# A change to a kernel

A Trainium2 kernel in Tile. Each change is traced through the code before it is run; then its result is given, and at the end why.

## The inputs

From the reference program:

~~~python
D_MODEL = 1024
BATCH = 1
SEQ = 256
DEPTH = 2
DEC_BATCH = 1
DEC_SEQ = 32
PAST_LEN = 128
CHUNK = 64
N_META = 16
QBLOCK = 128
MLA_HEADS = 4
MLA_Q_LORA = 256
MLA_KV_LORA = 128
MLA_NOPE = 64
MLA_ROPE = 32
MLA_V = 64
ROPE_THETA = 10000.0
SB_HEADS = 4
SB_DH = 64
DIFF_HEADS = 4
DIFF_DQK = 32
DIFF_DV = 64
DSA_HEADS = 4
DSA_DH = 64
IDX_HEADS = 8
IDX_DIM = 32
DSA_TOPK = 256
N_BRANCH = 4
BR_W = 256
D_FF = 4 * D_MODEL
T5_BUCKETS = 32
T5_MAX_DIST = 128
LN_EPS = 1e-5
RMS_EPS = 1e-6
NEG_INF = -1e30
DN_ALPHA = (2 * DEPTH) ** 0.25
DN_BETA = (8 * DEPTH) ** -0.25
IN_SIZES = (MLA_Q_LORA, MLA_KV_LORA, MLA_ROPE,
            SB_HEADS * SB_DH, SB_HEADS * SB_DH, SB_HEADS * SB_DH,
            DIFF_HEADS * 2 * DIFF_DQK, DIFF_HEADS * 2 * DIFF_DQK, DIFF_HEADS * DIFF_DV,
            DSA_HEADS * DSA_DH, DSA_HEADS * DSA_DH, DSA_HEADS * DSA_DH,
            IDX_HEADS * IDX_DIM, IDX_DIM, IDX_HEADS,
            N_BRANCH * D_MODEL)
D_IN = int(sum(IN_SIZES))
~~~

The reference program's inputs, by name, type and shape:

~~~text
x_prompt: float32 [1, 256, 1024]
x_sample: float32 [1, 32, 1024]
cache_mla_kv: float32 [2, 1, 128, 128]
cache_mla_pe: float32 [2, 1, 128, 32]
cache_sb_k: float32 [2, 1, 128, 4, 64]
cache_sb_v: float32 [2, 1, 128, 4, 64]
cache_diff_k: float32 [2, 1, 128, 4, 2, 32]
cache_diff_v: float32 [2, 1, 128, 4, 64]
cache_dsa_k: float32 [2, 1, 128, 4, 64]
cache_dsa_v: float32 [2, 1, 128, 4, 64]
cache_dsa_kidx: float32 [2, 1, 128, 32]
meta: float32 [16, 1024]
ln_in_g: float32 [1024]
ln_in_b: float32 [1024]
w_in: float32 [2, 1024, 7112]
mla_qnorm_g: float32 [2, 256]
mla_w_uq: float32 [2, 256, 384]
mla_kvnorm_g: float32 [2, 128]
mla_w_uk: float32 [2, 128, 4, 64]
mla_w_uv: float32 [2, 128, 4, 64]
diff_lambda: float32 [2, 4, 32]
diff_subln_g: float32 [2, 64]
rel_bias: float32 [32, 8]
w_br: float32 [2, 4, 256, 1024]
w_out: float32 [2, 1024, 1024]
ln1_g: float32 [2, 1024]
ln1_b: float32 [2, 1024]
w_ff1: float32 [2, 1024, 4096]
b_ff1: float32 [2, 4096]
w_ff2: float32 [2, 4096, 1024]
b_ff2: float32 [2, 1024]
ln2_g: float32 [2, 1024]
ln2_b: float32 [2, 1024]
~~~

## The kernel

This version passes the check below. Parts that the changes do not touch are left out, as marked.

~~~python
import math
from contextlib import ExitStack
import numpy as np
import concourse.bass as bass
import concourse.tile as tile
from concourse import mybir
from concourse._compat import with_exitstack
F32 = mybir.dt.float32
F32R = mybir.dt.float32r
BF16 = mybir.dt.bfloat16
AF = mybir.ActivationFunctionType
OP = mybir.AluOpType
AX = mybir.AxisListType
PSUM = bass.MemoryType.PSUM
L = 2
# ... lines 16 to 18 left out
NM, NP, NS, NPAST = 16, 256, 32, 128
TP = NM + NP
T = TP + NS
KW = TP + NPAST + NS
ALPHA = (2 * L) ** 0.25
RMS_EPS, LN_EPS = 1e-6, 1e-5
NEG = -1e30
# ... lines 26 to 28 left out
CG = [(16 + 64 * c, 80 + 64 * c) for c in range(4)]
C_ID, C_DUP64, C_DUP32, C_BLK, C_TRI, C_CS, C_SEL = 0, 128, 256, 384, 512, 640, 944
C_N = C_SEL + 16
P_LN = 16
# ... lines 33 to 39 left out
OUTS = {'y': (D, T), 'ckv': (L, 128, T), 'kpe': (L, 32, T), 'sbk': (L, 256, T), 'sbv': (L, T, 256),
        'dfk': (L, 256, T), 'dfv': (L, T, 256), 'dsk': (L, 256, T), 'dsv': (L, T, 256), 'ki': (L, 32, T)}
@with_exitstack
def trunk(ctx: ExitStack, tc, I, O):
    nc = tc.nc
    PE, ACT, DVE, POOL, SP = nc.tensor, nc.scalar, nc.vector, nc.gpsimd, nc.sync
    ep = lambda *a, **k: ctx.enter_context(tc.tile_pool(*a, **k))
    cst = ep(name="cst", bufs=1)
# ... lines 48 to 51 left out
    ctx.enter_context(tc.manual_schedule(engines={mybir.EngineType.PE}))
    def bank(name):
        return ps.tile([128, 512], F32, name=name, tag="mm", bufs=4)
    def bank2(name):
        return ps.tile([128, 2, 512], F32, name=name, tag="at", bufs=2)
    def tbank(name):
        return ps.tile([128, 512], F32, name=name, tag="mm", bufs=4)
    def a_tile(shape, name, dt=F32):
        return sb.tile(shape, dt, name=name, tag="a", bufs=8)
# ... lines 61 to 64 left out
    def e_tile(shape, name, dt=F32):
        return sb.tile(shape, dt, name=name, tag="e", bufs=7)
    def s_tile(shape, name):
        return sb.tile(shape, F32, name=name, tag="s", bufs=20)
    def behind(inst, first):
        if first is not None:
            tc.add_manual_dep(inst.ins, first.ins.name, mybir.DependencyInfo(
                mybir.DependencyClass.NoSync, mybir.DependencyReason.DATA), reason="issue order")
        return inst
    vec = cst.tile([128, P_LN + L * P_N], F32, name="vec")
    ACT.preload_act_table_set("natural_log_exp_and_others")
    con = cst.tile([128, C_N], F32, name="con")
    rb = g_tile([32, RL + 8], "rb")
    negf = e_tile([128, 512], "negf")
# ... lines 79 to 84 left out
    ones = cst.tile([128, 128], F32, name="ones")
    trir = cst.tile([128, 128], F32R, name="trir")
    DVE.memset(ones, 1.0 / D)
    nones = cst.tile([128, 128], F32R, name="nones")
    DVE.tensor_scalar(nones, ones, -1.0 * D, None, op0=OP.mult)
    negb = cst.tile([128, 512], BF16, name="negb")
    identb = cst.tile([128, 128], BF16, name="identb")
    xh = cst.tile([128, KT, T + 2], F32R, name="xh")
# ... lines 93 to 101 stand in the diff
    bias_m = [cst.tile([128, NM], F32, name=f"bm{b}") for b in range(2)]
# ... lines 103 to 108 stand in the diff
            tab = g_tile([128, 2, RL], "tab")
            p = bank2("tabp")
            for j in range(2):
                for half in range(2):
                    h = 4 * b + 2 * j + half
                    PE.matmul(p[64 * half:64 * half + 64, j, :RL], rb[:, RL + h:RL + h + 1].to_broadcast([32, 64]),
                              rb[:, 0:RL], start=True, stop=True)
            ACT.activation(tab, p[:, :, :RL], AF.Copy)
            base = dscr.offset + b * 2 * 128 * (RP + 1)
            for half in range(2):
                SP.dma_start(bass.AP(tensor=dscr.tensor, offset=base + half * 64 * (RP + 1) + (64 if half == 0 else 0),
# ... lines 120 to 122 left out
            for c in (3, 2, 1, 0):
                q0, w = CG[c]
                SP.dma_start(bias_c[b][c], bass.AP(tensor=dscr.tensor, offset=base + 64 + 271 - q0,
                                                   ap=[[RP, 128], [128 * (RP + 1), 2], [1, w]]))
            for t, w, k in ((bias_s[b], NPAST + NS, 271 - NPAST), (bias_m[b], NM, 271)):
                for j in range(2):
                    SP.dma_start(t[64 * j:64 * j + 64], bass.AP(
# ... lines 130 to 136 left out
    class Step:
        def __init__(self, l, name, i, mm, after=None, now=False, pre=None, mid=None, lo=DVE, hold=False, lag=1, one=None):
            self.l, self.c, self.mm, self.after, self.now, self.pre, self.mid, self.lo, self.hold, self.lag, self.one, self.n = (
                l, BLK[name][0] + i, mm, after, now, pre, mid, lo, hold, 0 if now else lag, one, 0)
    def load(st):
        st.raw = wp.tile([128, 1024], F32, name="raw", tag="raw", bufs=3)
        SP.dma_start(st.raw, I['w'][st.l, st.c])
    def split(st):
        st.hi = wp.tile([128, 1024], F32R, name="whi", tag="whi", bufs=3)
        ACT.activation(st.hi, st.raw, AF.Copy)
        st.lo_t = wp.tile([128, 1024], F32R, name="wlo", tag="wlo", bufs=3)
        st.lo.tensor_tensor(st.lo_t, st.raw, st.hi.bitcast(F32), OP.subtract)
    def mm3(out, st, wcol, mh, ml, start, stop):
        PE.matmul(out, st.hi[:, wcol], mh, start=start, stop=False)
        PE.matmul(out, st.hi[:, wcol], ml, start=False, stop=False)
        PE.matmul(out, st.lo_t[:, wcol], mh, start=False, stop=stop)
    def rsqrt(v, n, out=None):
        y = out if out is not None else e_tile([128, T], "y")[:, :n]
        ACT.activation(y, v, AF.Ln)
        ACT.activation(y, y, AF.Exp, scale=-0.5)
        DVE.scalar_tensor_tensor(v, v, -0.5, y, op0=OP.mult, op1=OP.mult)
        DVE.tensor_tensor(v, v, y, OP.mult)
        rsqrt.last = DVE.scalar_tensor_tensor(y, v, 1.5, y, op0=OP.add, op1=OP.mult)
        return y
    class Norm:
# ... lines 162 to 165 left out
        def rk(self, kt):
            return self.r[kt // 4][:, kt % 4, self.c0:T]
        def part(self, kt, eng, operand=True):
            if operand:
                self.operand_of(kt)
            self.sums(kt, eng, eng)
        def operand_of(self, kt):
            c0, g, r = self.c0, vec[:, self.g + kt:self.g + kt + 1], self.rk(kt)
# ... lines 174 to 180 left out
        def sums(self, kt, e2, e1):
# ... lines 182 to 186 left out
            else:
                sq = e_tile([128, T], "sq")[:, self.c0:]
# ... lines 189 to 191 left out
        def stats(self):
            c0 = self.c0
            p = bank2("st")
            for i in range(2):
                PE.matmul(p[:, i, c0:T], ones, self.s[i][:, c0:], start=True, stop=True)
            self.mu, self.rs = (s[:, c0:] for s in self.s)
            ACT.activation(self.mu, p[:, 0, c0:T], AF.Copy)
            v = e_tile([128, T], "v")[:, c0:]
            DVE.tensor_tensor(v, self.mu, self.mu, OP.mult)
            self.first = DVE.scalar_tensor_tensor(v, p[:, 1, c0:T], LN_EPS, v, op0=OP.add, op1=OP.subtract)
            rsqrt(v, T - c0, out=self.rs)
            self.last = rsqrt.last
        def center(self, kt, eng):
            i = eng.tensor_tensor(self.rk(kt), self.rk(kt), self.mu, OP.subtract)
            if eng is DVE:
                behind(i, self.first if kt < 3 else self.last)
        def scale(self, kt, eng):
            eng.tensor_tensor(self.rk(kt), self.rk(kt), self.rs, OP.mult)
        def gain(self, kt):
            DVE.scalar_tensor_tensor(self.rk(kt), self.rk(kt), vec[:, self.g + kt:self.g + kt + 1], self.rs,
                                     op0=OP.mult, op1=OP.mult)
        def operand(self, kt):
# ... lines 214 to 217 left out
        def fold(self, p, a, scale=1.0, bias=None):
            c0 = self.c0
            gb = s_tile([128, 2], "gb")
            DVE.tensor_scalar(gb[:, 0:1], p[:, T:T + 1], -1.0, None, op0=OP.mult)
            if bias is None:
                DVE.tensor_scalar(gb[:, 1:2], p[:, T + 1:T + 2], scale, None, op0=OP.mult)
            else:
                DVE.tensor_tensor(gb[:, 1:2], p[:, T + 1:T + 2], bias, OP.add)
            u = e_tile([128, T], "u")
            behind(DVE.scalar_tensor_tensor(u[:, a:], self.mu[:, a - c0:], gb[:, 0:1], p[:, a:T],
                                            op0=OP.mult, op1=OP.add), self.last)
            return u, gb[:, 1:2]
    norm = [None]
    def layer(l):
        c0 = 0 if l == 0 else NM
        pv = P_LN + l * P_N
        pcol = lambda k: vec[:, pv + k:pv + k + 1]
        nm = norm[0]
        R = {}
# ... lines 237 to 241 left out
        def feat(name, i, after, width, fold=False, **k):
            box = {}
            def one(st, kt, k):
# ... lines 245 to 247 left out
                PE.matmul(box['p'][:, w], (st.lo_t if k == 2 else st.hi)[:, 128 * kt:128 * kt + 128],
                          (xl if k == 1 else xh)[:, kt, w], start=st.n == 0, stop=st.n == 3 * KT - 1)
                st.n += 1
            def mm(st, half):
                for kt in range(4 * half, 4 * half + 4):
                    for k in range(3):
                        one(st, kt, k)
            k['one'] = one
            return add(name, i, mm, lambda st: after(box['p']), **k)
        def q_after(dst, scale, nrm):
            def after(p):
                if nrm is None:
                    ACT.activation(dst()[:, c0:T], p[:, c0:T], AF.Copy, scale=scale)
                else:
                    u, b = nrm.fold(p, c0, scale)
                    DVE.tensor_tensor(u[:, c0:], u[:, c0:], nrm.rs[:, c0 - nrm.c0:], OP.mult)
                    ACT.activation(dst()[:, c0:T], u[:, c0:], AF.Identity, scale=scale, bias=b)
            return after
        def k_after(t, j, out_name, past):
            def after(p):
                k = t()
                ACT.activation(k[:, j, 0:TP], p[:, 0:TP], AF.Copy)
                DVE.tensor_copy(k[:, j, TP + NPAST:KW], p[:, TP:T])
                o = O[out_name][l].rearrange("(j p) t -> p j t", p=128)
                SP.dma_start(o[:, j, 0:TP], k[:, j, 0:TP])
                SP.dma_start(o[:, j, TP:T], k[:, j, TP + NPAST:KW])
            return after
        def v_steps(blk, key, **kw):
            def after(i):
                def f(p):
                    t = R[key, i] = sb.tile([128, T], F32, name="vf", tag="vf", bufs=2)
                    ACT.activation(t, p[:, 0:T], AF.Copy)
                    done.add((key, i))
                return f
            for i in range(2):
                feat(blk, i, after(i), 'k', **kw)
        def lane_v():
            for key, out_name, past in (('VC', 'dfv', 2), ('VD', 'dsv', 0), ('VB', 'sbv', 1)):
                for i in range(2):
# ... lines 287 to 305 stand in the diff
        hr = lambda h: slice(64 * (h % 2), 64 * (h % 2) + 64)
        def scores(g, qf, kf):
            p = bank2("sc")
            if g in ('s', 'm'):
                q0, k0, w = (TP, TP, NPAST + NS) if g == 's' else (0, 0, NM)
                for h in range(4):
                    PE.matmul(p[32 * h:32 * h + 32, 0, :w], qf(h, slice(q0, q0 + 32)), kf(h, slice(k0, k0 + w)),
                              start=True, stop=True)
                return p[:, 0:1, :w], w
            q0, w = CG[g]
            for j in range(2):
                for half in range(2):
                    h = 2 * j + half
                    PE.matmul(p[64 * half:64 * half + 64, j, :w], qf(h, slice(q0, q0 + 64)), kf(h, slice(0, w)),
                              start=True, stop=True)
            return p[:, :, :w], w
        def softmax(src, n, w):
# ... lines 323 to 325 left out
            e = e_tile([128, 2, w], "e")
            for j in range(n):
                ACT.activation(e[:, j], src[:, j], AF.Exp, bias=mx[:, j:j + 1], accum_out=sm[:, j:j + 1])
            rc = s_tile([128, 2], "rc")
            DVE.reciprocal(rc[:, :n], sm[:, :n])
            for j in range(n):
                DVE.tensor_scalar(e[:, j], e[:, j], rc[:, j:j + 1], None, op0=OP.mult)
            return e
        def put_pt(g, e, w):
            p = tbank("tp")
            def turn(c, j, k0, kn):
                off = 0 if kn > 64 or k0 == 0 else 64
                PE.transpose(p[0:off + kn, c:c + 128], e[:, j, k0 - off:k0 + kn], ident)
                return p[off:off + kn]
# ... lines 340 to 346 stand in the diff
                DVE.tensor_copy(PT0[0:16, :, 0:16], p[0:16, 0:128].rearrange("k (h q) -> k h q", h=4)[:, :, 0:16])
                return
            q0 = CG[g][0]
            tiles = [(PT0, 0, 0, min(w, 128))]
            if w > 128:
                tiles.append((PT1, 80, 128, min(w, 240) - 128))
            if w > 240:
                tiles.append((PT2, 208, 240, 32))
            for t in (tiles[:2], tiles[2:]):
                if t and t[0][0] is PT2:
                    yield
                    p = tbank("tp")
                rows = [[turn(256 * i + 128 * j, j, k0, kn) for j in range(2)][0]
                        for i, (_, _, k0, kn) in enumerate(t)]
                for i, (pt, qoff, k0, kn) in enumerate(t):
                    dst = pt[0:kn, :, q0 - qoff:q0 - qoff + 64]
# ... lines 363 to 374 left out
                        yield from put_pt(*a)
                yield
            for a in q:
                if a:
                    yield from put_pt(*a)
                yield
# ... lines 381 to 389 stand in the diff
            for i in range(n):
                for half in range(2):
                    vv, pp, a, b = tt[half][i]
                    PE.matmul(p[64 * half:64 * half + 64, j, a:b], vv, pp, start=i == 0, stop=True,
                              skip_group_check=True)
        def av(terms):
# ... lines 396 to 399 left out
        def o_put(key, src):
            o = R[key] = o_tile([128, 2, 2, T], key, F32R)
            ACT.activation(o[:, 0, :, c0:], src, AF.Copy)
            DVE.tensor_tensor(o[:, 1, :, c0:], src, o[:, 0, :, c0:].bitcast(F32), OP.subtract)
            done.add(key)
# ... lines 405 to 411 left out
        def rope(p, scale, a, out):
            DVE.scalar_tensor_tensor(out, p[64:96, a:T], scale, CS[64:96, a:], op0=OP.mult, op1=OP.mult)
            t = e_tile([128, T], "t2")[64:96, a:]
            DVE.scalar_tensor_tensor(t, p[96:128, a:T], scale, CS[96:128, a:], op0=OP.mult, op1=OP.mult)
            POOL.tensor_tensor(out, out, t, OP.add)
        def misc_after(p):
            kiT = R['DK'][:, 2]
            for qd in range(4):
# ... lines 420 to 422 left out
                (ACT.activation(dst[:, TP + NPAST:KW], p[0:32, TP:T], AF.Copy) if qd % 2 else
                 DVE.tensor_copy(dst[:, TP + NPAST:KW], p[0:32, TP:T]))
            SP.dma_start(O['ki'][l][:, 0:TP], kiT[0:32, 0:TP])
            SP.dma_start(O['ki'][l][:, TP:T], kiT[0:32, TP + NPAST:KW])
            wiT = R['wiT'] = e_tile([128, T], "wiT")
# ... lines 428 to 431 left out
            SP.dma_start(O['kpe'][l], KPE[64:96])
            done.add('misc')
        def lane_d():
# ... lines 435 to 438 left out
            pw = tbank("pw")
            for c in range(4):
                for par in range(2):
                    PE.matmul(pw[64 * par:64 * par + 64, 4 * c:4 * c + 4], wiT[32:64, CG[c][0]:CG[c][0] + 64],
                              con[32:64, C_SEL + 4 * par:C_SEL + 4 * par + 4], start=True, stop=True)
            for qd in range(4):
                PE.matmul(pw[32 * qd:32 * qd + 32, 16:18], wiT[32:64, TP:T],
# ... lines 446 to 449 left out
            for g, w in [(g, CG[g][1]) for g in range(4)] + [('s', NPAST + NS)]:
# ... lines 451 to 457 left out
            def index(g, part, acc, w):
# ... lines 459 to 465 left out
                else:
                    q0 = CG[g][0]
# ... lines 468 to 533 left out
        def lane_c():
# ... lines 535 to 543 left out
            DVE.tensor_scalar(lam[:, 3:4], pcol(P_SUB), 1.0 - lam_init, None, op0=OP.mult)
# ... lines 545 to 548 left out
            def rows(src, bias, w, out):
                s = e_tile([128, 2, w], "s")
                DVE.tensor_tensor(s, src, bias[:, None, :].to_broadcast([128, 2, w]), OP.add)
# ... lines 552 to 554 left out
                for i in range(2):
                    ACT.activation(s[:, i], s[:, i], AF.Exp, bias=mx[:, i:i + 1], accum_out=sm[:, i:i + 1])
                rc = s_tile([128, 2], "rc2")
                DVE.reciprocal(rc, sm)
                DVE.tensor_tensor(rc[:, 1:2], rc[:, 1:2], lam[:, 2:3], OP.mult)
                DVE.tensor_scalar(s[:, 0], s[:, 0], rc[:, 0:1], None, op0=OP.mult)
                DVE.scalar_tensor_tensor(out, s[:, 1], rc[:, 1:2], s[:, 0], op0=OP.mult, op1=OP.add)
            def front(u):
                g, j = u
                p = bank2("sc")
                if g in ('s', 'm'):
                    q0, k0, w = (TP, TP, NPAST + NS) if g == 's' else (0, 0, NM)
                    for h in range(4):
                        for i in range(2):
                            r = 64 * (h % 2) + 32 * i
                            PE.matmul(p[32 * h:32 * h + 32, i, :w], CQ[r:r + 32, h // 2, q0:q0 + 32],
                                      CK[r:r + 32, h // 2, k0:k0 + w], start=True, stop=True)
                    bias = bias_s[0] if g == 's' else bias_m[0]
                else:
                    q0, w = CG[g]
                    for i in range(2):
                        for half in range(2):
                            r = 64 * half + 32 * i
                            PE.matmul(p[64 * half:64 * half + 64, i, :w], CQ[r:r + 32, j, q0:q0 + 64],
                                      CK[r:r + 32, j, 0:w], start=True, stop=True)
                    bias = bias_c[0][g][:, j]
                if j == 0:
                    cur['e'] = e_tile([128, 2, w], "e")
                rows(p[:, :, :w], bias, w, cur['e'][:, j])
# ... lines 584 to 593 left out
            for j in range(2):
                sq = e_tile([128, T], "sqc")
                ACT.activation(sq[:, c0:], po[:, j, c0:T], AF.Square)
                sqs.append(sq)
            yield
            pr = bank2("rms")
            for j in range(2):
                PE.matmul(pr[:, j, c0:T], blk64, sqs[j][:, c0:], start=True, stop=True)
            for j in range(2):
                v = e_tile([128, T], "v")[:, c0:]
                DVE.tensor_scalar(v, pr[:, j, c0:T], RMS_EPS, None, op0=OP.add)
                rs = rsqrt(v, T - c0)
                DVE.scalar_tensor_tensor(oc[:, j], oc[:, j], lam[:, 3:4], rs, op0=OP.mult, op1=OP.mult)
            yield
            o_put('oC', oc)
# ... lines 609 to 616 stand in the diff
                tt = []
                hi = o_tile([128, 2, 512], "thi", F32R)
# ... lines 619 to 626 stand in the diff
                    t = e_tile([128, 512], "t")
                    ACT.activation(t, z, AF.Abs)
                    ACT.activation(t, t, AF.Exp, scale=-1.0)
                    ACT.activation(t, t, AF.Ln, bias=1.0)
                    DVE.scalar_tensor_tensor(t, z, 0.0, t, op0=OP.max, op1=OP.add)
                    th, tl = hi[:, half], sb.tile([128, 512], F32R, name="tl", tag="tl", bufs=2)
                    ACT.activation(th, t, AF.Copy)
                    DVE.tensor_tensor(tl, t, th.bitcast(F32), OP.subtract)
# ... lines 635 to 638 left out
                a = a_tile([128, 2, 512], "aB")
                for half in range(2):
                    z = pz[:, half]
                    mm = lambda w, o, t: PE.matmul(o, w, t, start=False, stop=True, skip_group_check=True)
                    for t in tt[half]:
                        mm(trir, z, t)
# ... lines 645 to 651 stand in the diff
            yield from need('VB')
            vt = R['VB']
# ... lines 654 to 662 stand in the diff
            t = R['ckr'] = R['lat'][:, 0]
            ACT.activation(t, p[:, 0:T], AF.Copy)
            sq = R['cks'] = R['lat'][:, 1]
            ACT.activation(sq, p[:, 0:T], AF.Square)
            done.add('ackv')
        def cq_after(j):
            def after(p):
# ... lines 670 to 673 left out
                sq = R['cqs'][j] = R['lat'][:, 2 + j]
                ACT.activation(sq[:, c0:], p[:, c0:T], AF.Square)
# ... lines 676 to 678 left out
        def lane_a0():
            yield from need('ackv')
            wt = g_tile([128, 512 + KW], "wt")
            wu, ckv = wt[:, 0:512], wt[:, 512:512 + KW]
            SP.dma_start(wu, I['wu'][l])
            SP.dma_start(ckv[:, TP:TP + NPAST], I['pckv'][l])
            pr = tbank("rms")
            PE.matmul(pr[:, 0:T], ones, R['cks'], start=True, stop=True)
            v = e_tile([128, T], "v")
            DVE.tensor_scalar(v, pr[:, 0:T], 8.0, RMS_EPS, op0=OP.mult, op1=OP.add)
            rs = rsqrt(v, T)
            for (a, b, o0) in ((0, TP, 0), (TP, T, TP + NPAST)):
                DVE.scalar_tensor_tensor(ckv[:, o0:o0 + b - a], R['ckr'][:, a:b], pcol(P_KVN), rs[:, a:b],
                                         op0=OP.mult, op1=OP.mult)
            SP.dma_start(O['ckv'][l][:, 0:TP], ckv[:, 0:TP])
            SP.dma_start(O['ckv'][l][:, TP:T], ckv[:, TP + NPAST:KW])
            yield
            yield from need('acq')
            pr = tbank("rms")
            for j in range(2):
                PE.matmul(pr[:, c0:T], ones, R['cqs'][j][:, c0:], start=j == 0, stop=j == 1)
            v = e_tile([128, T], "v")[:, c0:]
            DVE.tensor_scalar(v, pr[:, c0:T], 4.0, RMS_EPS, op0=OP.mult, op1=OP.add)
            rs = rsqrt(v, T - c0)
            cq = R['cq']
            for j in range(2):
                DVE.scalar_tensor_tensor(cq[:, j, c0:], cq[:, j, c0:], pcol(P_QN + j), rs, op0=OP.mult, op1=OP.mult)
            cqr = R['cqr'] = g_tile([128, 2, 2, T], "cqr", F32R)
            ACT.activation(cqr[:, 0, :, c0:], cq[:, :, c0:], AF.Copy)
            DVE.tensor_tensor(cqr[:, 1, :, c0:], cq[:, :, c0:], cqr[:, 0, :, c0:].bitcast(F32), OP.subtract)
# ... lines 709 to 711 left out
            KA = R['KA'] = [a_tile([96, 2, KW], f"KA{i}") for i in range(2)]
            for h in range(4):
                kk = KA[h // 2][64:96, h % 2]
                POOL.tensor_copy(kk[:, 0:TP], R['KPE'][64:96, 0:TP])
                POOL.tensor_copy(kk[:, TP + NPAST:KW], R['KPE'][64:96, TP:T])
                SP.dma_start(kk[:, TP:TP + NPAST], I['ppe'][l])
            for j in range(2):
                p = tbank("kn")
                for half in range(2):
                    h = 2 * j + half
                    PE.matmul(p[64 * half:64 * half + 64, 0:KW], wu[:, 64 * h:64 * h + 64], ckv, start=True, stop=True)
# ... lines 723 to 739 stand in the diff
            yield from take('A')
            QA, KA, vt = R['QA'], R['KA'], R['VA']
            def front(g):
                src, w = scores(g, lambda h, c: QA[:, h, c], lambda h, c: KA[h // 2][:, h % 2, c])
                return g, softmax(src, src.shape[1], w), w
            yield from pipeline(GROUPS, front)
            po = av(av_pt(vt))
            lock[0] = None
            o_put('oA', po[:, :, c0:T])
        def uq_mm(st, half):
            assert 'cqr' in done, cur_step
            if half == 0:
                R['QA'] = a_tile([96, 4, T], "QA")
            cqr, QA, sc = R['cqr'], R['QA'], 96.0 ** -0.5
            for h in (0, 1) if half == 0 else (2, 3):
# ... lines 755 to 758 left out
                ACT.activation(QA[0:64, h, c0:], p[0:64, c0:T], AF.Copy, scale=sc)
# ... lines 760 to 762 left out
        def d_pre():
            R['DQ'] = a_tile([128, 4, T], "DQ")
            qq = a_tile([128, 4, T], "CBQ")
            R['CQ'], R['BQ'] = qq[:, 0:2], qq[:, 2:4]
        def mark(f, key):
            def after(p):
                f(p)
                done.add(key)
            return after
        qcol = lambda key, j: (lambda: R[key][:, j])
        feat('qi', 0, q_after(qcol('DQ', 2), 1.0, nm), 'q', fold=True, pre=lambda: d_pre(), hold=True,
             lag=1 if l else 2)
        feat('qi', 1, mark(q_after(qcol('DQ', 3), 1.0, nm), 'qi'), 'q', fold=True, mid=(lambda: nm.stats()) if l else None)
        def apply1():
            for kt in range(8):
                nm.center(kt, DVE)
        def apply2():
            for kt in range(8):
                nm.gain(kt)
        feat('dq', 0, q_after(qcol('DQ', 0), 0.125, nm), 'q', fold=True, pre=apply1 if l else None,
             mid=None if l else (lambda: nm.stats()), lo=POOL if l else DVE)
# ... lines 784 to 787 left out
        feat('bq', 0, q_after(qcol('BQ', 0), 0.125, nm), 'q', fold=True, lo=POOL)
        feat('bq', 1, mark(q_after(qcol('BQ', 1), 0.125, nm), 'BQ'), 'q', fold=True)
        def misc_pre():
            for kt in range(8):
                nm.operand(kt)
            if c0:
                POOL.memset(R['BQ'][:, :, 0:c0], 0.0)
            R['DK'] = a_tile([128, 3, KW], "DK")
            SP.dma_start(R['DK'][:, 2, TP:TP + NPAST], I['pki'][l])
            SP.dma_start(R['DK'][:, 0:2, TP:TP + NPAST], I['pk'][l, 0])
# ... lines 798 to 800 left out
        def ck_pre():
            R['CK'] = a_tile([128, 2, KW], "CK")
            SP.dma_start(R['CK'][:, :, TP:TP + NPAST], I['pk'][l, 2])
# ... lines 804 to 808 left out
            R['BK'] = a_tile([128, 2, KW], "BK")
# ... lines 810 to 829 left out
        def br_step(n, i, first=False, last=False):
            def mm(st, half):
                assert ('o' + 'ABCD'[n]) in done and ('g', n, i) in done, (cur_step, done, n)
                if first and i == 0 and half == 0:
                    merged.extend(a_tile([128, 4, T], "mg") for _ in range(2))
                if last and half == 0:
                    R['mh', i], R['ml', i] = (a_tile([128, 4, T], k, F32R) for k in ("mh", "ml"))
                o = R['o' + 'ABCD'[n]]
                for dd in (0, 1) if half == 0 else (2, 3):
                    p = bank("br")
                    for k in range(2):
                        mm3(p[:, c0:T], st, slice(512 * k + 128 * dd, 512 * k + 128 * dd + 128),
                            o[:, 0, k, c0:], o[:, 1, k, c0:], k == 0, k == 1)
                    gg, mg = gates[n, i][:, dd, c0:], merged[i][:, dd, c0:]
                    if first:
                        DVE.tensor_tensor(mg, p[:, c0:T], gg, OP.mult)
                    else:
                        DVE.tensor_tensor(gg, p[:, c0:T], gg, OP.mult)
                        (DVE if last and dd == 3 else POOL).tensor_tensor(mg, mg, gg, OP.add)
                    if last:
                        h, lo = R['mh', i][:, dd, c0:], R['ml', i][:, dd, c0:]
                        ACT.activation(h, mg, AF.Copy)
                        DVE.tensor_tensor(lo, mg, h.bitcast(F32), OP.subtract)
# ... lines 853 to 866 left out
        br_step(3, 0, first=True)
        br_step(3, 1, first=True)
# ... lines 869 to 874 left out
        br_step(0, 0, last=True)
        br_step(1, 1)
        gate_step(0, 7, now=True)
        br_step(0, 1, last=True)
        n1 = {}
        def out_step(d):
            box = {}
            def mm(st, half):
                if half == 0:
                    box['p'] = bank("op")
                if d == 0 and half == 0:
                    R['r'] = [a_tile([128, 4, T], "r") for _ in range(2)]
                    n1['n'] = Norm(R['r'], c0, pv + P_L1G, pv + P_L1B)
                for kt in range(4 * half, 4 * half + 4):
                    mm3(box['p'][:, c0:T], st, slice(128 * kt, 128 * kt + 128), R['mh', kt // 4][:, kt % 4, c0:],
                        R['ml', kt // 4][:, kt % 4, c0:], kt == 0, kt == KT - 1)
            def after(st):
                n = n1['n']
                r = n.rk(d)
                DVE.scalar_tensor_tensor(r, xl[:, d, c0:T].bitcast(F32), ALPHA, box['p'][:, c0:T],
                                         op0=OP.mult, op1=OP.add)
                DVE.scalar_tensor_tensor(r, xh[:, d, c0:T].bitcast(F32), ALPHA, r, op0=OP.mult, op1=OP.add)
                n.part(d, DVE if d == 7 else POOL)
            add('out', d, mm, after, now=d == 7, hold=d == 0)
        for d in range(8):
            out_step(d)
        hh = lambda part, f: R['ht'][f // 4, part][:, f % 4, c0:]
        def ff1_step(f):
            box = {}
            def mm(st, half):
                if half == 0:
                    box['p'] = bank("f1")
                    if f == 0:
                        R['ht'] = {}
                    if f % 4 == 0:
                        al = o_tile if f < 8 else a_tile if f < 20 else g_tile
                        for part in range(2):
                            R['ht'][f // 4, part] = al([128, 4, T], "ht", F32R)
                for kt in range(4 * half, 4 * half + 4):
                    mm3(box['p'][:, c0:T + 2], st, slice(128 * kt, 128 * kt + 128), xh[:, kt, c0:], xl[:, kt, c0:],
                        kt == 0, kt == KT - 1)
            def after(st):
                n = n1['n']
                u, b = n.fold(box['p'], c0, bias=pcol(P_F1B + f))
                u = u[:, c0:]
                POOL.tensor_tensor(u, u, n.rs, OP.mult)
                def rest():
                    ACT.activation(u, u, AF.Relu, bias=b)
                    ACT.activation(u, u, AF.Square)
                    ACT.activation(hh(0, f), u, AF.Copy)
                    DVE.tensor_tensor(hh(1, f), u, hh(0, f).bitcast(F32), OP.subtract)
                later.append(rest)
                if 4 <= f < 20 and f % 2 == 0:
                    d = (f - 4) // 2
                    n.center(d, POOL)
                    n.scale(d, POOL)
                    DVE.tensor_scalar(n.rk(d), n.rk(d), R['ag'][:, 0, d:d + 1], R['ag'][:, 1, d:d + 1],
                                      op0=OP.mult, op1=OP.add)
            def mid():
                if f == 1:
                    n1['n'].stats()
            def pre():
                if f == 3:
                    ag = R['ag'] = sb.tile([128, 2, 8], F32, name="ag", tag="ag", bufs=1)
                    DVE.tensor_scalar(ag[:, 0], vec[:, pv + P_L1G:pv + P_L1G + 8], ALPHA, None, op0=OP.mult)
                    DVE.scalar_tensor_tensor(ag[:, 1], vec[:, pv + P_L1B:pv + P_L1B + 8], ALPHA,
                                             vec[:, pv + P_F2B:pv + P_F2B + 8], op0=OP.mult, op1=OP.add)
            add('ff1', f, mm, after, now=f == 31, pre=pre, mid=mid, hold=f == 0)
        for f in range(32):
            ff1_step(f)
        def ff2_step(d, cidx):
            def mm(st, half):
                if half == 0 and cidx == 0:
                    R['p2'] = bank("f2")
                    if d == 0:
                        last = l + 1 == L
                        n1['m'] = Norm(R['r'], c0, pv + P_L2G, pv + P_L2B)
                        norm[0] = n1['m']
                for i in range(4 * half, 4 * half + 4):
                    f = 8 * cidx + i
                    mm3(R['p2'][:, c0:T], st, slice(128 * i, 128 * i + 128), hh(0, f), hh(1, f), f == 0, f == 31)
                if half == 1 and cidx == 3:
                    R['pp', d] = R['p2']
# ... lines 958 to 964 stand in the diff
                ff2_step(d, cidx)
        lanes = [lane_v(), lane_d(), chain(lane_c(), lane_b(), lane_a()), lane_a0()]
        return lanes
    def chain(*gens):
        for g in gens:
            yield from g
            if TRACE:
                print('  part', g.__name__, cur_step[0])
            yield
    warm = bank("warm")
    for _ in range(20):
        PE.matmul(warm[:, 0:128], nones, nones, start=True, stop=True)
    cur_step = [0]
    r0 = [a_tile([128, 4, T], "x") for _ in range(2)]
# ... lines 979 to 989 left out
    for l in range(L):
# ... lines 991 to 996 left out
    SP.dma_start(vec, I['vec'])
    def load_x(kt):
        SP.dma_start(r0[kt // 4][:, kt % 4], xr[:, kt])
    def load_half(st, h):
# ... lines 1001 to 1003 left out
        SP.dma_start(st.raw[:, c], I['w'][st.l, st.c, :, c])
    def split_half(st, h):
# ... lines 1006 to 1010 left out
        DVE.tensor_tensor(st.lo_t[:, c], st.raw[:, c], st.hi[:, c].bitcast(F32), OP.subtract)
# ... lines 1012 to 1020 left out
    SP.dma_start(rb[:, 0:RL], I['oh'])
    SP.dma_start(rb[:, RL:RL + 8], I['rb'])
    SP.dma_start(con, I['con'])
    SP.dma_start(negf, I['neg'])
    t_of = {}
    for n, a in enumerate(START):
# ... lines 1027 to 1031 left out
    for st in (A, B):
        for kt in range(8):
            for k in range(3):
                order.append((max(t_of[kt], t_of[st, kt // 4]) + (0, 0.3, 0.3)[k], st is B, kt, k, st))
    order.sort(key=lambda o: o[:4])
    def start(st, half):
        if half == 1:
            for _, _, kt, k, s in order:
                s.one(s, kt, k)
    A.mm, B.mm = (lambda st, half: None), start
    for kt in range(8):
# ... lines 1043 to 1045 left out
    for i, st in enumerate(queue):
# ... lines 1047 to 1068 left out
        st.mm(st, 0)
        if prev is not None and prev.hold:
            prev.mm(prev, 1)
# ... lines 1072 to 1074 left out
        if not st.hold:
            st.mm(st, 1)
        active = [g for g in active if g not in dead]
        for f in later:
            f()
        later.clear()
        if st.after:
            pending.append((i + st.lag, st))
        while pending and pending[0][0] <= i:
            s = pending.pop(0)[1]
            s.after(s)
# ... lines 1086 to 1103 stand in the diff
    large = 8 + (np.log(nf / np.float32(8)) / np.float32(math.log(16.0)) * np.float32(8)).astype(np.int32)
    return np.where(rel > 0, 16, 0) + np.where(n < 8, n, np.minimum(large, 15))
def _consts():
    c = np.zeros((128, C_N), np.float32)
    i = np.arange(128)
    c[:, C_ID:C_ID + 128] = np.eye(128)
    c[:, C_DUP64:C_DUP64 + 128] = (i[:, None] % 64 == i[None] % 64)
# ... lines 1111 to 1113 left out
    inv = np.float32(10000.0) ** (-np.arange(16, dtype=np.float32) / np.float32(16))
    pos = np.concatenate([np.arange(TP), NM + NPAST + np.arange(NS)]).astype(np.float32)
    ang = (pos[:, None] * inv[None]).astype(np.float32).T
    c[64:96, C_CS:C_CS + T] = np.concatenate([np.cos(ang)] * 2)
    c[96:128, C_CS:C_CS + T] = np.concatenate([-np.sin(ang), np.sin(ang)])
    for s in range(4):
        for par in range(2):
            c[32 + 2 * s + par, C_SEL + 4 * par + s] = 1.0 / 16
    for s in range(2):
        for qd in range(4):
            c[32 + 4 * s + qd, C_SEL + 8 + 2 * qd + s] = 1.0 / 16
# ... lines 1125 to 1135 stand in the diff
    x = np.concatenate([f['meta'], f['x_prompt'][0], f['x_sample'][0]], 0)
    w_in = f['w_in']
    sizes = dict(cq=256, ckv=128, kpe=32, bq=256, bk=256, bv=256, Cq=256, Ck=256, Cv=256,
                 dq=256, dk=256, dv=256, qi=256, ki=32, wi=8, gate=4096)
    o, off = 0, {}
    for k, n in sizes.items():
        off[k] = w_in[:, :, o:o + n]
        o += n
    W = np.zeros((L, NCH, 128, 1024), np.float32)
    def put(name, i, blk):
        W[:, BLK[name][0] + i] = blk
    def feat(a):
        return a.reshape(L, 8, 128, 128).transpose(0, 2, 1, 3).reshape(L, 128, 1024)
    kpe = off['kpe']
    sw = np.concatenate([kpe[..., 16:], kpe[..., :16]], -1)
    misc = np.concatenate([off['ki'], off['wi'], np.zeros((L, D, 24), np.float32), kpe, sw], -1)
    put('misc', 0, feat(misc))
    for name, src in (('qi', 'qi'), ('dq', 'dq'), ('dk', 'dk'), ('cq', 'Cq'), ('ck', 'Ck'), ('bq', 'bq'),
                      ('bk', 'bk'), ('acq', 'cq'), ('ackv', 'ckv'), ('gate', 'gate'), ('dv', 'dv'), ('cv', 'Cv'),
# ... lines 1155 to 1157 left out
    u = f['mla_w_uq'].reshape(L, 256, 4, 96)
    u = np.concatenate([u, u[..., 80:96], u[..., 64:80]], -1)
    put('uq', 0, u.reshape(L, 2, 128, 512).transpose(0, 2, 1, 3).reshape(L, 128, 1024))
    a = f['w_br'].reshape(L, 4, 2, 128, 2, 512).transpose(0, 1, 4, 3, 2, 5).reshape(L, 8, 128, 1024)
# ... lines 1162 to 1166 left out
    a = f['w_ff2'].reshape(L, 4, 8, 128, 8, 128).transpose(0, 4, 1, 3, 2, 5).reshape(L, 32, 128, 1024)
    for i in range(32):
        put('ff2', i, a[:, i])
    vec = np.zeros((128, P_LN + L * P_N), np.float32)
    col = lambda a: np.asarray(a).reshape(-1, 128).T
    vec[:, 0:8], vec[:, 8:16] = col(f['ln_in_g']), col(f['ln_in_b'])
    for l in range(L):
        b = P_LN + l * P_N
        for o0, a in ((P_QN, f['mla_qnorm_g'][l]), (P_KVN, f['mla_kvnorm_g'][l]),
                      (P_SUB, np.concatenate([f['diff_subln_g'][l]] * 2)), (P_L1G, f['ln1_g'][l]),
# ... lines 1177 to 1179 left out
            vec[:, b + o0:b + o0 + c.shape[1]] = c
    con, neg, oh = _consts()
    pk = np.stack([f[n].reshape(L, NPAST, 256).transpose(0, 2, 1).reshape(L, 2, 128, NPAST).transpose(0, 2, 1, 3)
                   for n in ('cache_dsa_k', 'cache_sb_k', 'cache_diff_k')], 1)
    pv = np.stack([f[n].reshape(L, NPAST, 256) for n in ('cache_dsa_v', 'cache_sb_v', 'cache_diff_v')], 1)
    ki = f['cache_dsa_kidx'][:, 0].transpose(0, 2, 1)
    wu = np.concatenate([f['mla_w_uk'].reshape(L, 128, 256), f['mla_w_uv'].reshape(L, 128, 256)], -1)
    ins = {'x': x.T, 'w': W, 'vec': vec, 'con': con, 'neg': neg, 'lam': f['diff_lambda'], 'oh': oh, 'rb': f['rel_bias'], 'pk': pk, 'pv': pv,
           'pki': np.concatenate([ki] * 4, 1), 'ppe': f['cache_mla_pe'][:, 0].transpose(0, 2, 1),
           'pckv': f['cache_mla_kv'][:, 0].transpose(0, 2, 1), 'wu': wu}
    return {k: np.ascontiguousarray(v, dtype=np.float32) for k, v in ins.items()}
def _unpack(r):
    y = r['y'].T
    tr = lambda n: r[n].transpose(0, 2, 1)
    rows = {'ckv': tr('ckv'), 'kpe': tr('kpe'), 'sbk': tr('sbk'), 'sbv': r['sbv'], 'dfk': tr('dfk'),
            'dfv': r['dfv'], 'dsk': tr('dsk'), 'dsv': r['dsv'], 'ki': tr('ki')}
    shp = {'ckv': (128,), 'kpe': (32,), 'sbk': (4, 64), 'sbv': (4, 64), 'dfk': (4, 2, 32), 'dfv': (4, 64),
           'dsk': (4, 64), 'dsv': (4, 64), 'ki': (32,)}
    out = [y[NM:TP][None], y[TP:][None]]
    for a, b in ((0, TP), (TP, T)):
        for n in ('ckv', 'kpe', 'sbk', 'sbv', 'dfk', 'dfv', 'dsk', 'dsv', 'ki'):
            out.append(rows[n][:, a:b].reshape((L, 1, b - a) + shp[n]))
    return tuple(np.ascontiguousarray(o) for o in out)
# ... lines 1203 to 1207 left out
    I = {k: nc.dram_tensor("in_" + k, v.shape, F32, kind="ExternalInput").ap() for k, v in arrays.items()}
# ... lines 1209 to 1213 left out
~~~

## The check

Each version is built for the chip and then run in the instruction-level simulator with its race detector on. The run must end, and the outputs must be finite and agree with the reference within bounds. A version can fail by a data race, a semaphore race, a deadlock, NaN or inf, wrong values, a read of memory that it has not written, or a refusal by the build. The simulator fills memory that was never written with NaN and refuses most reads of bytes that still belong to an earlier tile. Tile gives a tile its slot at its first write; tiles of one tag take their slots in the order in which the code first writes them, while other ready work may be reordered; a deadlock over slots is found when the kernel is built. The race detector takes semaphore waits and drains, with what follows from them, as order. Queue order serves between TensorE's matmuls and transposes, except in the row-tile case below; on another engine it does not order a compute instruction's write after an earlier compute instruction's read, whatever the distance. It also counts as data races, when nothing orders them, two engines on one PSUM bank and 32-partition quadrant, reads included; two matmuls from different row tiles of one tiling mode into one bank and quadrant; and two Pool instructions in which different Q7 cores both read or both write the same 16 partitions, the cores being counted from each operand's start partition. A wait on an engine's compute instruction covers its earlier compute instructions. Most reads of SBUF or PSUM bytes last written under another tensor's name are refused, padding included.

## Change 1, to the kernel above

~~~diff
--- before.py
+++ after.py
@@ -93,9 +93,8 @@
     xl = cst.tile([128, KT, T + 2], F32R, name="xl")
     PT0 = cst.tile([128, 4, TP], F32, name="PT0")
     PT1 = cst.tile([128, 4, 192], F32, name="PT1")
-    PT2 = cst.tile([32, 4, 64], F32, name="PT2")
+    PT2 = cst.tile([64, 4, 96], F32, name="PT2")
     PTP = cst.tile([128, 4, 32], F32, name="PTP")
-    PTN = cst.tile([32, 4, 32], F32, name="PTN")
     dscr = dr.tile([2, 2, 128, RP + 1], F32, name="dscr")
     bias_c = [[cst.tile([128, 2, w], F32, name=f"bc{b}{c}") for c, (_, w) in enumerate(CG)] for b in range(2)]
     bias_s = [cst.tile([128, NPAST + NS], F32, name=f"bs{b}") for b in range(2)]
@@ -103,6 +102,7 @@
     def setup_lane():
         POOL.memset(PT0, 0.0)
         POOL.memset(PT1, 0.0)
+        POOL.memset(PT2, 0.0)
         yield
         yield
         for b in (1, 0):
@@ -287,19 +287,18 @@
                     yield from need((key, i))
                     t = R[key, i]
                     if i == 0:
-                        vt = R[key] = a_tile([128, 5, 256], key)
+                        vt = R[key] = a_tile([128, 4, 256], key)
                         SP.dma_start(vt[:, 3], I['pv'][l, past])
                     c = slice(128 * i, 128 * i + 128)
                     p = tbank("vp")
                     for ti, t0 in enumerate((0, 128, 176)):
                         PE.transpose(p[:, 128 * ti:128 * ti + 128], t[:, t0:t0 + 128], ident)
                     ACT.activation(vt[:, 0:2, c], p[:, 0:256].rearrange("p (a b) -> p a b", a=2), AF.Copy)
-                    DVE.tensor_copy(vt[0:32, 2, c], p[64:96, 256:384])
-                    DVE.tensor_copy(vt[0:32, 4, c], p[96:128, 256:384])
+                    DVE.tensor_copy(vt[0:64, 2, c], p[64:128, 256:384])
                 o = O[out_name][l]
                 SP.dma_start(o[0:256].rearrange("(a p) c -> p a c", p=128), vt[:, 0:2])
                 SP.dma_start(o[256:272], vt[16:32, 2])
-                SP.dma_start(o[272:304], vt[0:32, 4])
+                SP.dma_start(o[272:304], vt[32:64, 2])
                 done.add(key)
                 yield
         GROUPS = [3, 2, 1, 0, 's'] + (['m'] if l == 0 else [])
@@ -340,7 +339,7 @@
             if g == 's':
                 a, b = turn(0, 0, 0, 128), turn(128, 0, 128, 32)
                 ACT.activation(PTP.rearrange("k h q -> k (h q)"), a[:, 0:128], AF.Copy)
-                DVE.tensor_copy(PTN.rearrange("k h q -> k (h q)"), b[:, 128:256])
+                DVE.tensor_copy(PT2[32:64, :, 64:96], b[:, 128:256].rearrange("k (h q) -> k h q", h=4))
                 return
             if g == 'm':
                 PE.matmul(p[0:16, 0:128], e[:, 0, 0:16], ident, start=True, stop=True)
@@ -381,9 +380,8 @@
         def av_pt(vt):
             return lambda h: [(vt[:, 0, 64 * h:64 * h + 64], PT0[:, h, c0:TP], c0, TP),
                               (vt[:, 1, 64 * h:64 * h + 64], PT1[:, h], 80, TP),
-                              (vt[0:32, 2, 64 * h:64 * h + 64], PT2[:, h], 208, TP),
-                              (vt[:, 3, 64 * h:64 * h + 64], PTP[:, h], TP, T),
-                              (vt[0:32, 4, 64 * h:64 * h + 64], PTN[:, h], TP, T)]
+                              (vt[0:64, 2, 64 * h:64 * h + 64], PT2[:, h], 208, T),
+                              (vt[:, 3, 64 * h:64 * h + 64], PTP[:, h], TP, T)]
         def av_pair(p, j, terms):
             tt = [terms(2 * j), terms(2 * j + 1)]
             n = len(tt[0])
@@ -609,8 +607,8 @@
         def lane_b():
             yield from need('BK', 'BQ')
             BQ, BK = R['BQ'], R['BK']
-            PIECES = ((0, 128, 0, TP, 0), (128, 128, 128, TP, 272), (240, 32, 240, TP, 416),
-                      (TP, 128, TP, T, 448), (TP + NPAST, 32, TP, T, 480))
+            PIECES = ((0, 0, 128, 0, TP, 0), (0, 128, 128, 128, TP, 272), (0, 240, 32, 240, TP, 416),
+                      (32, TP + NPAST, 32, TP, T, 448), (0, TP, 128, TP, T, 480))
             aw = []
             for j in range(2):
                 pz = bank2("z")
@@ -619,8 +617,8 @@
                 for half in range(2):
                     PE.matmul(pz[:, half], identb, negb, start=True, stop=True, skip_group_check=True)
                     r = slice(64 * half, 64 * half + 64)
-                    for k0, kn, qa, qb, o0 in PIECES:
-                        PE.matmul(pz[0:kn, half, o0:o0 + qb - qa], BK[r, j, k0:k0 + kn], BQ[r, j, qa:qb],
+                    for p0, k0, kn, qa, qb, o0 in PIECES:
+                        PE.matmul(pz[p0:p0 + kn, half, o0:o0 + qb - qa], BK[r, j, k0:k0 + kn], BQ[r, j, qa:qb],
                                   start=False, stop=True, skip_group_check=True)
                 for half in range(2):
                     z = pz[:, half]
@@ -645,7 +643,7 @@
                         mm(nones, z[:, 128:272], t[:, 272:416])
                         mm(nones[0:32], z[:, 128:416].rearrange("k (a q) -> k a q", a=2)[:, :, 112:144],
                            t[0:32, None, 416:448].to_broadcast([32, 2, 32]))
-                        mm(nones[0:32], z[:, 448:480], t[0:32, 480:512])
+                        mm(nones[32:64], z[:, 480:512], t[32:64, 448:480])
                 ACT.activation(a, pz, AF.Exp)
                 aw += [a[:, 0], a[:, 1]]
                 yield
@@ -654,9 +652,8 @@
             po = av(lambda h: [
                 (vt[:, 0, 64 * h:64 * h + 64], aw[h][:, c0:272], c0, TP),
                 (vt[:, 1, 64 * h:64 * h + 64], aw[h][:, 272:416], 128, TP),
-                (vt[0:32, 2, 64 * h:64 * h + 64], aw[h][0:32, 416:448], 240, TP),
-                (vt[:, 3, 64 * h:64 * h + 64], aw[h][:, 448:480], TP, T),
-                (vt[0:32, 4, 64 * h:64 * h + 64], aw[h][0:32, 480:512], TP, T)])
+                (vt[0:64, 2, 64 * h:64 * h + 64], aw[h][0:64, 416:480], 240, T),
+                (vt[:, 3, 64 * h:64 * h + 64], aw[h][:, 480:512], TP, T)])
             o_put('oB', po[:, :, c0:T])
         def ckv_after(p):
             R['lat'] = g_tile([128, 4, T], "lat")
@@ -723,17 +720,15 @@
                 ACT.activation(KA[j][0:64, 0], p[0:64, 0:KW], AF.Copy)
                 DVE.tensor_copy(KA[j][0:64, 1], p[64:128, 0:KW])
                 yield
-            vt = R['VA'] = a_tile([128, 5, 256], "VA")
+            vt = R['VA'] = a_tile([128, 4, 256], "VA")
             p = bank2("va")
-            for i, (k0, kn) in enumerate(((0, 128), (128, 128), (240, 32), (TP, 128))):
-                PE.matmul(p[0:kn, i // 2, 256 * (i % 2):256 * (i % 2) + 256], ckv[:, k0:k0 + kn], wu[:, 256:512],
-                          start=True, stop=True)
+            for k0, p0, kn, i in ((0, 0, 128, 0), (128, 0, 128, 1), (240, 0, 32, 2), (TP + NPAST, 32, 32, 2),
+                                  (TP, 0, 128, 3)):
+                PE.matmul(p[p0:p0 + kn, i // 2, 256 * (i % 2):256 * (i % 2) + 256], ckv[:, k0:k0 + kn],
+                          wu[:, 256:512], start=True, stop=True)
             ACT.activation(vt[:, 0:2], p[:, 0].rearrange("p (a b) -> p a b", a=2), AF.Copy)
-            DVE.tensor_copy(vt[0:32, 2], p[0:32, 1, 0:256])
+            DVE.tensor_copy(vt[0:64, 2], p[0:64, 1, 0:256])
             DVE.tensor_copy(vt[:, 3], p[:, 1, 256:512])
-            p = tbank("va")
-            PE.matmul(p[0:32, 0:256], ckv[:, TP + NPAST:KW], wu[:, 256:512], start=True, stop=True)
-            DVE.tensor_copy(vt[0:32, 4], p[0:32, 0:256])
             done.add('VA')
         def lane_a():
             yield from need('QA', 'VA')
@@ -958,7 +953,11 @@
             def after(st):
                 m = n1['m']
                 DVE.tensor_tensor(m.rk(d), m.rk(d), R['pp', d][:, c0:T], OP.add)
-                m.part(d, DVE if d == 7 else POOL, operand=l + 1 < L)
+                if d == 7 and l + 1 == L:
+                    m.sq = e_tile([128, T], "sq")[:, c0:]
+                    ACT.activation(m.sq, m.rk(7), AF.Square)
+                else:
+                    m.part(d, DVE if d == 7 else POOL, operand=l + 1 < L)
             add('ff2', 4 * d + cidx, mm, after if cidx == 3 else None, now=d == 7)
         for d in range(8):
             for cidx in range(4):
@@ -1086,18 +1085,28 @@
         prev = st
     assert not active
     m = norm[0]
-    m.stats()
+    p = [tbank("st")[:, m.c0:T] for _ in range(2)]
+    for i in (1, 0):
+        PE.matmul(p[i], ones, m.s[i][:, m.c0:], start=True, stop=False)
+    for i, last in ((0, m.rk(7)), (1, m.sq)):
+        PE.matmul(p[i], ones, last, start=False, stop=True)
+    m.mu, m.rs = (s[:, m.c0:] for s in m.s)
+    v, mm = (e_tile([128, T], k)[:, m.c0:] for k in ("v", "mm"))
+    ACT.activation(mm, p[0], AF.Square)
+    DVE.tensor_copy(m.mu, p[0])
+    m.first = m.last = DVE.scalar_tensor_tensor(v, p[1], LN_EPS, mm, op0=OP.add, op1=OP.subtract)
+    rsqrt(v, T - m.c0, out=m.rs)
+    for kt in (4, 5, 6, 7, 0, 1, 2, 3):
+        m.center(kt, POOL if kt >= 4 else DVE)
     yo = O['y'].rearrange("(k p) t -> p k t", p=128)
-    for kt in range(8):
-        m.center(kt, POOL if kt % 4 == 3 else DVE)
-    for kt in range(8):
-        m.gain(kt)
-        b = vec[:, m.b + kt:m.b + kt + 1]
-        if kt % 4 == 3:
-            POOL.tensor_scalar(m.rk(kt), m.rk(kt), b, None, op0=OP.add)
+    for n, kt in enumerate((0, 4, 1, 2, 5, 3, 6, 7)):
+        m.scale(kt, POOL if kt in (4, 5) else DVE)
+        g, b = (vec[:, o + kt:o + kt + 1] for o in (m.g, m.b))
+        if kt in (6,):
+            DVE.tensor_scalar(m.rk(kt), m.rk(kt), g, b, op0=OP.mult, op1=OP.add)
         else:
-            ACT.activation(m.rk(kt), m.rk(kt), AF.Identity, bias=b)
-        SP.dma_start(yo[:, kt, NM:], m.rk(kt))
+            ACT.activation(m.rk(kt), m.rk(kt), AF.Identity, bias=b, scale=g)
+        (SP if n % 2 else ACT).dma_start(yo[:, kt, NM:], m.rk(kt))
 def _t5_bucket(rel):
     n = np.abs(rel)
     nf = np.maximum(n, 1).astype(np.float32)
@@ -1125,11 +1134,12 @@
     b = _t5_bucket(np.arange(RL) - 271)
     oh = np.zeros((32, RL), np.float32)
     oh[b, np.arange(RL)] = 1.0
-    neg = np.zeros((128, 512), np.float32)
-    for k0, kn, q0, q1, o0 in ((0, 128, 0, TP, 0), (128, 112, 128, TP, 272), (240, 32, 240, TP, 416)):
-        k, q = k0 + i[:, None], np.arange(q0, q1)[None]
-        neg[:, o0:o0 + q1 - q0] = np.where((k < q) & (i[:, None] < kn), 0.0, NEG)
-    neg[:, 480:512] = np.where(i[:, None] < np.arange(32)[None], 0.0, NEG)
+    neg = np.full((128, 512), NEG, np.float32)
+    neg[:, 480:512] = 0.0
+    for p0, pn, k0, q0, q1, o0 in ((0, 128, 0, 0, TP, 0), (0, 112, 128, 128, TP, 272), (0, 32, 240, 240, TP, 416),
+                                   (32, 32, TP, TP, T, 448)):
+        k, q = k0 + np.arange(pn)[:, None], np.arange(q0, q1)[None]
+        neg[p0:p0 + pn, o0:o0 + q1 - q0] = np.where(k < q, 0.0, NEG)
     return c, neg, oh
 def _layout(inp):
     f = {k: np.asarray(v) for k, v in inp.items()}
~~~

### Trace

1. The hunks, in order.
- H1: `PT2` grows from [32,4,64] to [64,4,96]; `PTN` is removed.
- H2: `POOL.memset(PT2, 0.0)` is added.
- H3: `lane_v`: `vt` shrinks to [128,4,256] (tag "a"); one copy `vt[0:64, 2, c]` from `p[64:128, 256:384]`; the sample output reads `vt[32:64, 2]`.
- H4: `put_pt` group 's' writes `PT2[32:64, :, 64:96]` from `b`.
- H5: `av_pt` has four terms; the third has K=64 and columns 208:T.
- H6, H7: `PIECES` gains a partition offset; sample-new scores go to `pz[32:64, half, 448:480]`, sample-past scores to columns 480:512.
- H8: the carry matmul becomes `mm(nones[32:64], z[:, 480:512], t[32:64, 448:480])`.
- H9: the AV terms of `lane_b` are merged the same way.
- H10: `VA` comes from five matmuls in one `bank2`; the `tbank("va")` block is removed.
- H11: the last ff2 `after` of layer 1 writes `m.sq` (tag "e") instead of calling `part`.
- H12: final statistics in two `tbank("st")` tiles (tag "mm"); new engines and order for center, scale, affine and store.
- H13: the host mask `neg` is rebuilt.

2. H3. The constants are TP=272, T=304, KW=432. The third transpose covers tokens 176:304, so partitions 64:128 hold tokens 240:304. Then `vt[0:32,2]` holds 240:272 and `vt[32:64,2]` holds 272:304, which matches both output DMAs. The copy has one PSUM input and shifts 64 partitions; `DVE.tensor_copy(KA[j][0:64, 1], p[64:128, 0:KW])` has the same form. Every later reader of slot 2 stops at partition 64, so the unwritten rows 64:128 stay unread.

3. H1, H2, H4, H5. `turn(128, 0, 128, 32)` has kn=32 and k0=128, so off=64. It transposes `e[:, 0, 64:160]` into `p[0:96, 128:256]` and returns `p[64:96]`, the 32 new sample keys. Columns are (h q) = 4×32, so the source is [32,4,32] like the destination. Chunk 3 (q0=208, w=272) writes `PT2[0:32, :, 0:64]` with qoff=208. The blocks [32:64, 0:64] and [0:32, 64:96] are written by the memset only and stay zero in both layers. Columns 208:304 are 96 wide, equal to the last dimension of `PT2`. The three memsets write separate tensors from partition 0, so each Q7 core keeps its own 16 partitions.

4. Accumulation in `av_pair`. The term i=0 has start=True and writes c0:272 on 64 partitions, clearing the bank's bits on those two quadrants. Term i=2 adds onto 208:272, where bits are set, and overwrites 272:304, where they are clear. Term i=3 adds onto 272:304. The Trainium skill, "PSUM — Partial Sum Buffer", states this per-element rule for matmuls without `first_mm`. The K=64 operands start at partition 0 between K=128 neighbours, so no second row tile of that mode meets them in the bank.

5. H6, H7, H13. Could the new output partition start a row-tile conflict? The row tile follows `r`, and each `half` has its own bank, so all pieces in a bank share one row tile. The offset 32 is a column position. `identb @ negb` fills all 128×512 with start=True first. Mask: columns 448:480 are open only on rows 32:64 with k<q, both counted from TP. Columns 416:448 are open on rows 0:32 only. Columns 480:512 are all zero. Hence `aw[h][0:64, 416:480]` is block diagonal after Exp, and its 64 columns match outputs 240:304.

6. H8. For either half, the printed sequence is `mm(trir, z, t)`, a `nones` matmul not printed in full, `mm(nones, z[:, 128:272], ...)`, then two K=32 matmuls.
- First: `nones[0:32]` with `t[0:32, None, 416:448]`, row position 0, M=128, output on partitions 0:128 of bank `pz[:, half]`, columns 240:272 and 384:416.
- Second, before the change: `nones[0:32]` with `t[0:32, 480:512]`, row position 0 again.
- Second, after the change: `nones[32:64]` with `t[32:64, 448:480]`, row position 32, output `z[:, 480:512]` on partitions 0:128 of the same bank.

The Trainium skill, "TensorE: Matmul & The Clock Gate", states that the row of the tile position comes from the operands' start partition, and that matmuls in distinct row groups run concurrently. Both have K=32 and M=128, so they share a tiling mode and differ in row tile. They are adjacent on the PE queue with no other engine's instruction between them. The check excludes queue order across row tiles. The Trainium skill, "PSUM — Partial Sum Buffer", states that different row tiles may not access one bank at once, and that disjoint columns do not help. Does any line add a wait? No semaphore or drain is printed between them. This is a race on all four quadrants, first met at layer 0, j=0, half=0, with the first `t` of `tt[0]`. The values themselves are right: rows 32:64 of columns 448:480 are the new keys that every past key must carry.

7. `trir` over columns 448:480. Masked rows have z near -1e30, so Abs, Exp and Ln give 0 and max(z,0) is 0. Those rows add nothing, and rows 32:64 see the same triangle as rows 0:32 did. The contents of `trir` are left out.

8. H10. Slots i=0,1 fill bank 0. In bank 1, keys 240:272 go to partitions 0:32 and keys 400:432 to partitions 32:64, columns 0:256; keys 272:400 go to columns 256:512. All have K=128 from partition 0. Each is start and stop, so cleared bits cost nothing and data stays. `p[0:64, 1, 0:256]` is fully written. The removed block took only its own "mm" slot with it.

9. H11, H12. `m.s` lacks tile 7, and the second pair of matmuls adds `ones @ rk(7)` and `ones @ sq`. The two groups sit in separate tiles, so the start of `p[0]` leaves the bits of `p[1]` alone. `ACT` Square and `DVE.tensor_copy` both read `p[0]`; Tile serializes two engines on one bank within a tensor. `m.mu` overwrites `s[0]` after its PE read, a tracked write after read; `center(7)` follows the PE read of `rk(7)` likewise. Tag "e" holds sq, v, mm and no y because `out=m.rs`, well under 7. The POOL ops touch SBUF only, 128 partitions from 0. `behind(i, self.last)` orders centers after an instruction that does not need them, so no cycle forms. Each kt gets center, scale, then g and b once. The body of `sums` is partly left out.

10. Weighing. Shapes, initial writes, masks and accumulation bits close in steps 2 to 5 and 7 to 9, and no build refusal follows from the printed lines. Step 6 stays open: two adjacent K=32 matmuls from row tiles 0 and 32 write one bank on the same quadrants on every schedule. The forecast is a data race in `lane_b` of layer 0.

Verdict before the run: it fails with a data race (chance of passing: 24 in 100).

### Result

The version failed with a data race.

~~~text
PsumBankConflict: PSUM bank conflict (core 0): PE WRITE(z_1944) and the earlier PE WRITE(z_1944) both use PSUM bank 4, partitions 0-31, and nothing orders them: the earlier instruction is PE instruction #1022 and engine PE is only synchronized with PE instructions through #977. PSUM collision: two Tensor Engine matmuls from different row tiles (stationary operands at SBUF partitions 0 and 32, tiling mode 32x128) write the same PSUM bank quadrant (partitions 0-127 and 0-127) without ordering. The PE array runs different row tiles of one tiling mode concurrently; on trn2 this is NRT error 1004 (PSUM_COLLISION) at 4 or more fp32 columns per matmul and silently wrong sums at 1-2 columns.
Prior Instruction I-2154 :  PE Matmult out=[dt.float32@z_1944_set+240:[[1024, 128], [144, 2], [1, 32]]] in=[dt.float32r@thi_1945_set+416:[[1024, 32], [0, 2], [1, 32]], dt.float32r@nones_79_set:[[128, 32], [1, 128]]] start_tensor_calc=False stop_tensor_calc=True tile_size=(32, 128) tile_position=(0, 0) 
Current Instruction I-2155 :  PE Matmult out=[dt.float32@z_1944_set+480:[[1024, 128], [1, 32]]] in=[dt.float32r@thi_1945_set+33216:[[1024, 32], [1, 32]], dt.float32r@nones_79_set+4096:[[128, 32], [1, 128]]] start_tensor_calc=False stop_tensor_calc=True tile_size=(32, 128) tile_position=(32, 0) 
~~~

## Trying a fix

Step 6 found this: I-2154 is `nones[0:32]` at tile_position (0, 0), I-2155 is `nones[32:64]` at (32, 0), both tile_size (32, 128) on bank 4. The repair must remove that second row tile; using all 128 rows does, since the other rows of 448:480 are masked.

~~~diff
--- before.py
+++ after.py
@@ -644,5 +644,5 @@
                         mm(nones[0:32], z[:, 128:416].rearrange("k (a q) -> k a q", a=2)[:, :, 112:144],
                            t[0:32, None, 416:448].to_broadcast([32, 2, 32]))
-                        mm(nones[32:64], z[:, 480:512], t[32:64, 448:480])
+                        mm(nones, z[:, 480:512], t[:, 448:480])
                 ACT.activation(a, pz, AF.Exp)
                 aw += [a[:, 0], a[:, 1]]
~~~

With K=128 the matmul covers the whole row dimension, so no second 32-row tile meets `nones[0:32]`. Rows 0:32 and 64:128 of columns 448:480 stand near -1e30, which makes both `th` and `tl` zero there, so the carried sum is unchanged. Tile, slot and instruction counts stay equal. The remaining risk is a fault the race hid, likeliest in the final statistics, where the body of `sums` is partly left out; that weighs less than the closed race. Chance of passing: 85 in 100.

The patched version passed the check.

The run confirms that the collision is gone and that no other fault shows in the simulator; the patched version was not run on a chip. The patch cures the fault: a 128-row matmul leaves no second 32-row tile writing beside `nones[0:32]`. The new layout of the change is kept, and only the restriction of this matmul to rows 32:64 is given up, whose added rows carry zeros. The try said that the repair must remove the second row tile; a wait between the two matmuls would also order them. Those zeros rest on the filling of `negb` and `identb`, whose lines are left out; the values that passed agree with them.

## Why change 1 failed

The rule, stated by the message and by the Trainium skill, "PSUM — Partial Sum Buffer": different row tiles of one tiling mode run concurrently and may not write one bank and quadrant unordered. Before the change the second matmul also read `nones[0:32]`, the same row tile, so queue order served. A chip would be harmed: with 32 columns the skill page gives error 1004 (not run on a chip).

The trace in hindsight. One detail of step 6 was false: it lists a `nones` matmul not printed in full after `mm(trir, z, t)`, but that call is line 644 and the hunk begins at line 645 with `mm(nones, z[:, 128:272], t[:, 272:416])`, so no matmul stands between them. The slip does not touch the colliding pair. Step 6 decided the case, and its pair, row positions, shared mode and missing wait hold. The offset +480 and the tensor `thi_1945` fit its first `t` at half=0; layer 0 and j=0 are likely, not printed. Step 7 rested on the left-out contents of `trir`, step 9 on the partly left-out `sums` and on Tile serializing the two readers of `p[0]`, and step 3 on the left-out chunk copy into `PT2`. The patched version, which differs only in the one matmul, passes, which settles those doubts for the simulator. The trace named no second fault.

To carry over. When a change moves the start partition of a matmul's operands with fewer than 128 rows, list the matmuls of the same tile size that write the same PSUM bank and quadrant. Two different row positions there collide without a wait, even on disjoint columns.
